# A change to a kernel

A Trainium2 kernel in raw Bass. Each change is traced through the code before it is run; then its result is given, and at the end why.

## The inputs

From the reference program:

~~~python
D_MODEL = 1024
BATCH = 1
SEQ = 512
DEPTH = 1
MLA_HEADS = 8
MLA_NOPE = 64
MLA_ROPE = 32
MLA_V = 64
MLA_QK = MLA_NOPE + MLA_ROPE
MLA_Q_RANK = 384
MLA_KV_RANK = 256
ROPE_THETA = 10000.0
NSA_HEADS = 8
NSA_KV_HEADS = 2
NSA_GROUP = NSA_HEADS // NSA_KV_HEADS
NSA_HEAD_DIM = 64
N_BRANCH = 3
CMP_BLOCK = 32
CMP_STRIDE = 16
CMP_HIDDEN = 128
SEL_BLOCK = 64
SEL_TOP_N = 16
WINDOW = 512
FORCE_SCORE = 1e4
REL_BUCKETS = 32
REL_MAX_DIST = 128
D_FF = 4 * D_MODEL
Q_BLOCK = 128
SEL_Q_BLOCK = 64
EPS = 1e-6
MLA_OUT = MLA_HEADS * MLA_V
NSA_OUT = NSA_HEADS * NSA_HEAD_DIM
MIX_WIDTH = MLA_OUT + NSA_OUT
IN_SPLIT_SIZES = (MLA_Q_RANK, MLA_KV_RANK, MLA_ROPE, NSA_HEADS * NSA_HEAD_DIM,
                  2 * N_BRANCH * NSA_KV_HEADS * NSA_HEAD_DIM, N_BRANCH * NSA_HEADS)
D_IN = sum(IN_SPLIT_SIZES)
kernel_name = "hymba_mla_nsa_hybrid_block"
_drawn_inputs = setup_inputs
def setup_inputs(seed: int = 0) -> dict:
    key = jax.random.key(seed)
    ks = jax.random.split(key, 21)
    L = DEPTH
    def nrm(k, shape, scale):
        return jax.random.normal(k, shape, jnp.float32) * scale
    def gain(k, shape):
        return 1.0 + 0.01 * jax.random.normal(k, shape, jnp.float32)
    return {
        "x": nrm(ks[0], (BATCH, SEQ, D_MODEL), 1.0),
        "ln1_g": gain(ks[1], (L, D_MODEL)),
        "w_in": nrm(ks[2], (L, D_MODEL, D_IN), D_MODEL ** -0.5),
        "mla_cq_norm_g": gain(ks[3], (L, MLA_Q_RANK)),
        "mla_ckv_norm_g": gain(ks[4], (L, MLA_KV_RANK)),
        "mla_w_uq": nrm(ks[5], (L, MLA_Q_RANK, MLA_HEADS * MLA_QK), MLA_Q_RANK ** -0.5),
        "mla_w_ukv": nrm(ks[6], (L, MLA_KV_RANK, MLA_HEADS * (MLA_NOPE + MLA_V)), MLA_KV_RANK ** -0.5),
        "mla_q_gain": gain(ks[7], (L, MLA_QK)),
        "mla_k_gain": gain(ks[8], (L, MLA_QK)),
        "nsa_q_gain": gain(ks[9], (L, NSA_HEAD_DIM)),
        "nsa_k_gain": gain(ks[10], (L, N_BRANCH, NSA_HEAD_DIM)),
        "nsa_cmp_pe": nrm(ks[11], (L, 2, CMP_BLOCK, NSA_HEAD_DIM), 0.1),
        "nsa_cmp_w1": nrm(ks[12], (L, 2, CMP_BLOCK * NSA_HEAD_DIM, CMP_HIDDEN), (CMP_BLOCK * NSA_HEAD_DIM) ** -0.5),
        "nsa_cmp_w2": nrm(ks[13], (L, 2, CMP_HIDDEN, NSA_HEAD_DIM), CMP_HIDDEN ** -0.5),
        "rel_bias": nrm(ks[14], (REL_BUCKETS, NSA_HEADS), 0.5),
        "grp_norm_mla": gain(ks[15], (L, MLA_OUT)),
        "grp_norm_nsa": gain(ks[16], (L, NSA_OUT)),
        "w_o": nrm(ks[17], (L, MIX_WIDTH, D_MODEL), MIX_WIDTH ** -0.5),
        "ln2_g": gain(ks[18], (L, D_MODEL)),
        "w_up": nrm(ks[19], (L, D_MODEL, D_FF), D_MODEL ** -0.5),
        "w_down": nrm(ks[20], (L, D_FF, D_MODEL), D_FF ** -0.5),
    }
def setup_inputs(seed=0):
    import zlib
    import numpy as np
    out = dict(_drawn_inputs(seed))
    spreads = {}
    factors = {'ln1_g': 4.749,
     'mla_cq_norm_g': 8.0,
     'mla_ckv_norm_g': 7.623,
     'mla_q_gain': 8.0,
     'mla_k_gain': 8.0,
     'nsa_q_gain': 8.0,
     'nsa_k_gain': 8.0,
     'grp_norm_mla': 8.0,
     'grp_norm_nsa': 8.0,
     'ln2_g': 7.643}
    for name, (base, spread) in spreads.items():
        noise = np.random.default_rng([zlib.crc32(name.encode()), seed]).standard_normal(out[name].shape)
        drawn = base * np.exp(spread * noise) if base else spread * noise
        out[name] = __import__('jax').numpy.asarray(drawn.astype(out[name].dtype))
    for name, factor in factors.items():
        out[name] = (out[name] * factor).astype(out[name].dtype)
    return out
~~~

## The kernel

This version passes the check below. Parts that the changes do not touch are left out, as marked.

~~~python
from contextlib import ExitStack
import concourse.bass as bass
import numpy as np
from concourse import mybir
F32 = mybir.dt.float32
F32R = mybir.dt.float32r
ALU = mybir.AluOpType
ACT = mybir.ActivationFunctionType
AX = mybir.AxisListType
P = 128
D_MODEL, SEQ, D_FF = 1024, 512, 4096
NT = SEQ // P
KD = D_MODEL // P
HEADS = 8
NOPE, ROPE, QK, VD = 64, 32, 96, 64
Q_RANK, KV_RANK = 384, 256
HD = 64
CMP_BLOCK, CMP_STRIDE, CMP_HIDDEN = 32, 16, 128
N_CMP = SEQ // CMP_STRIDE - 1
NC = 32
# ... lines 21 to 34 left out
RAW, RING = 3, 5
def weight_pieces():
    out = []
    def add(what, count, width, split=True, first=0):
        out.extend((what, i, width, split) for i in range(first, count))
# ... lines 40 to 49 left out
    for half in range(2):
# ... lines 51 to 54 left out
PIECES = weight_pieces()
PIECE_AT = {(what, i): n for n, (what, i, _, _) in enumerate(PIECES)}
# ... lines 57 to 62 left out
class Signal:
# ... lines 64 to 66 left out
    def mark(self, key=0):
        self.count += self.step
        self.known[self.name, key] = self.count
        return self.sem, self.step
    def at(self, key=0):
        return self.sem, self.known.get((self.name, key), self.step)
UNITS = [("mla", t, h) for t in range(NT) for h in range(HEADS)]
N_MLA = len(UNITS)
for _b, _t in (("sel", 3), ("win", 3), ("sel", 2), ("win", 2), ("cmp", 3), ("sel", 1), ("cmp", 2), ("win", 1), ("cmp", 1),
               ("sel", 0), ("win", 0), ("cmp", 0)):
    UNITS += [(_b, _t, h) for h in range(1 if _b == "cmp" else HEADS)]
OUTS = list(dict.fromkeys(u[0:2] for u in UNITS))
QK_ROWS = [(b, t) for b in ("uq", "ukv") for t in range(NT)]
# ... lines 80 to 88 stand in the diff
ROW_END = [unit_of(r, 3) for r in range(len(ROWS))]
DENSE = [("cq", t) for t in range(NT)] + [("ckv", t) for t in range(NT)]
# ... lines 91 to 98 stand in the diff
def last_user(piece):
    what, i, _, _ = PIECES[piece]
# ... lines 101 to 107 stand in the diff
        return (*what, i)
    return (what, NT - 1)
SPLIT_AFTER, SPLIT_AT_UNIT = {}, {}
_early = (("cq", NT - 1), ("ckv", NT - 1), ("uq", NT - 1, 1), ("ukv", NT - 1, 1))
# ... lines 112 to 119 stand in the diff
        SPLIT_AFTER.setdefault(DENSE[DENSE.index(_g) - 1], []).append(_n)
    else:
        SPLIT_AFTER.setdefault(_g, []).append(_n)
def out_of(n):
    return OUTS.index(UNITS[n][0:2])
CONST_AT, _at = {}, 0
for _name, _n in (("ident", P), ("mask", SEQ), ("rope", NT * 64), ("g_q", QK), ("g_k", QK), ("g_nq", HD), ("g_nk", 3 * HD),
# ... lines 127 to 129 left out
    CONST_AT[_name] = (_at, _n)
    _at += _n
CONST_COLS = _at
def build(nc, a, out, known):
    with ExitStack() as ctx:
# ... lines 135 to 150 left out
        act_hi = place("act_hi", KD * SEQ, F32R).rearrange("p (k s) -> p k s", k=KD)
        act_lo = place("act_lo", KD * SEQ, F32R).rearrange("p (k s) -> p k s", k=KD)
# ... lines 153 to 190 left out
        ln_sq = place("ln_sq", D_MODEL, at=r_work + 8192)
# ... lines 192 to 205 left out
        gain_ln2 = place("gain_ln2", D_MODEL, at=r_mv + 4096)
# ... lines 207 to 223 left out
        ss_ln, rs_ln = stat(NT), stat(NT)
# ... lines 225 to 232 left out
        D, T, S, O = banks[0:2], banks[2:4], banks[4:6], banks[6:8]
# ... lines 234 to 239 left out
        gaing_in, gain2_in, y_out = signal("gaing_in", 16), signal("gain2_in", 16), signal("y_out", 16)
        hi_done, lo_done = signal("hi_done"), signal("lo_done")
        piece_used, taps_used = signal("piece_used"), signal("taps_used")
        dense_done, turned = signal("dense_done"), signal("turned")
        scores, half_scored, mixed = signal("scores"), signal("half_scored"), signal("mixed")
        squares, copied, turn_hi = signal("squares"), signal("copied"), signal("turn_hi")
        probs, relu_done, a_hi_done = signal("probs"), signal("relu_done"), signal("a_hi_done")
        act_pt, exp_small = signal("act_pt"), signal("exp_small")
        summed, scaled, turn_lo = signal("summed"), signal("scaled"), signal("turn_lo")
        lows, dve_pt, o_used = signal("lows"), signal("dve_pt"), signal("o_used")
        mixed_last = signal("mixed_last")
        dve_step, x2_done, sq_done, a_lo_done = signal("dve_step"), signal("x2_done"), signal("sq_done"), signal("a_lo_done")
# ... lines 252 to 255 left out
        def bank_of(kind, key):
            return known.get(("bank", kind, key), 0)
        def raw_free(n):
            what, i, _, split = PIECES[n]
            if split:
                return lo_done.at(n)
# ... lines 262 to 268 stand in the diff
                return mixed.at((*what, NT - 1)) if i == UP_HALF // 2 - 1 else piece_used.at(n)
            if i % last < last - 1:
                return piece_used.at(n)
            return dense_done.at(last_user(n))
        def up_bank(half, f):
            return ((S + O) if half == 0 else (D + T))[f % 4]
        def down_banks(half, c):
            return (D + T) if (half + c) % 2 == 0 else (S + O)
# ... lines 277 to 280 left out
        def _(sp):
            for t in range(NT):
                sp.dma_start(x[:, t, :], a["x"][t * P:(t + 1) * P, :]).then_inc(*x_in[t].mark())
            for n, (what, i, width, split) in enumerate(PIECES):
# ... lines 285 to 294 left out
        def _(pool):
# ... lines 296 to 304 left out
            for name, tab in (("g_q", tab_q), ("g_k", tab_k)):
                g = const(name)
                for n, lo, hi in ((0, 0, NOPE), (NOPE, NOPE, QK), (QK, NOPE + 16, QK), (QK + 16, NOPE, NOPE + 16)):
                    w = hi - lo
                    gain = g[:, lo:hi].unsqueeze(1).to_broadcast([P, NT, w])
                    if n == 0:
                        ins = pool.tensor_scalar(tab[:, :, 0:w], gain, 1.0, 1.0, ALU.mult, ALU.mult)
                    else:
                        ins = pool.tensor_tensor(tab[:, :, n:n + w], gain, rope[:, :, n - NOPE:n - NOPE + w], ALU.mult)
                ins.then_inc(*pool_step.mark(name))
            def rsqrt(key, out_, in_, width, after=None):
                pool.tensor_scalar(in_, in_, 1.0 / width, EPS, ALU.mult, ALU.add).then_inc(*pool_step.mark(("ms", key)))
# ... lines 317 to 320 left out
            for t in range(NT):
                pool.wait_ge(*squares.at(("ln1", t)))
# ... lines 323 to 325 left out
            for c, (b, width) in enumerate((("cq", Q_RANK), ("ckv", KV_RANK))):
                for t in range(NT):
                    pool.wait_ge(*squares.at((b, t)))
                    rsqrt((b, t), rs_c[:, c * NT + t:c * NT + t + 1], ss_c[:, c * NT + t:c * NT + t + 1], width)
            def head_rsqrt(name, t):
# ... lines 331 to 333 left out
                if name == "ukv":
                    pool.tensor_scalar(ss, ss, ss_kr[:, t:t + 1], 1.0, ALU.add, ALU.mult).then_inc(*pool_step.mark(("kr", t)))
                    pool.wait_ge(*pool_step.at(("kr", t)))
                rsqrt((name, t), rs, ss, QK)
            def rotate(name, t):
# ... lines 339 to 346 left out
                for lo, src in ((0, NOPE + 16), (16, NOPE)):
                    sin = tab[:, t, QK + lo:QK + lo + 16].unsqueeze(1).to_broadcast([P, HEADS, 16])
                    ins = pool.tensor_tensor(tmp[:, :, lo:lo + 16], row[:, :, src:src + 16], sin, ALU.mult)
                ins.then_inc(*pool_step.mark(("rot", name, t)))
                pool.wait_ge(*pool_step.at(("rot", name, t)))
                pool.wait_ge(*dve_step.at(("gain", name, t)))
                pool.tensor_tensor(fin[:, :, NOPE:QK], fin[:, :, NOPE:QK], tmp, ALU.add).then_inc(*roped.mark((name, t)))
# ... lines 354 to 359 left out
            pool.wait_ge(*dense_done.at(("ukv", NT - 1, 1)))
# ... lines 361 to 367 left out
            pool.wait_ge(*mixed.at(N_MLA - 1))
# ... lines 369 to 373 left out
            pool.dma_start(gain_ln2, a["gain_ln2"]).then_inc(*gain2_in.mark())
            def mix_row_of(g, t):
                pool.wait_ge(*squares.at(("mix", g, t)))
# ... lines 377 to 381 left out
                if i >= 2:
                    pool.wait_ge(*turned.at(("mix", *MIXES[i - 2])))
                pool.wait_ge(*rsqrt_done.at(("mix", g, t)))
# ... lines 385 to 388 left out
            def sum_branches(kind, t):
# ... lines 390 to 392 left out
                pool.tensor_tensor(o_nsa[:, t % 2, :], o_nsa[:, t % 2, :], raw_row[:, PARTS.index((kind, t)) % 2, :], ALU.add).then_inc(*o_summed.mark((kind, t)))
# ... lines 394 to 398 left out
            rsqrt("kc", kc_rs[0:64, :], kc_ss[0:64, :], HD)
            sum_branches("win", 2)
            for t in (3, 2):
                sum_branches("cmp", t)
                mix_row_of(1, t)
            for kind in ("win", "cmp"):
# ... lines 405 to 411 stand in the diff
        def _(act):
            act.dma_start(gain_ln1, a["gain_ln1"]).then_inc(*gain1_in.mark())
            act.dma_start(consts[:, 0:CONST_LOADED], a["consts"]).then_inc(*consts_in.mark())
            act.dma_start(gain_c, a["gain_c"]).then_inc(*gainc_in.mark())
            def split_hi(n):
                m, width = SPLIT_AT[n], PIECES[n][2]
                act.wait_ge(*raw_in[n % RAW].at(n))
                if m >= RING:
                    act.wait_ge(*used_by(SPLITS[m - RING]))
                act.activation(w_hi[:, m % RING, 0:width], raw[:, n % RAW, 0:width], ACT.Copy).then_inc(*hi_done.mark(n))
            def after(group):
                for n in SPLIT_AFTER.get(group, ()):
                    split_hi(n)
            def to_hi(key, dst, cols, width):
                act.wait_ge(*turned.at(key))
                src = TD[bank_of("T", key)][:, 0:cols * width].rearrange("p (k s) -> p k s", k=cols)
                if key[0] == "mix":
                    src = backwards(src)
                act.activation(dst, src, ACT.Copy).then_inc(*turn_hi.mark(key))
            for t in range(NT):
                act.wait_ge(*x_in[t].at())
                if t:
                    act.wait_ge(*squares.at(("ln1", t - 1)))
                act.activation(ln_sq, x[:, t, :], ACT.Square, accum_out=ss_ln[:, t:t + 1]).then_inc(*squares.mark(("ln1", t)))
# ... lines 436 to 442 left out
            for t in range(NT):
                key = ("cq", t)
                act.wait_ge(*dense_done.at(key))
                bank = D[bank_of("D", key)]
                if t:
                    act.wait_ge(*squares.at(("cq", t - 1)))
                act.activation(square[:, 0:Q_RANK], bank[:, 0:Q_RANK], ACT.Square, accum_out=ss_c[:, t:t + 1]).then_inc(*squares.mark(key))
                act.activation(c_row[:, t, 0:Q_RANK], bank[:, 0:Q_RANK], ACT.Copy).then_inc(*copied.mark(key))
                after(key)
            for t in range(NT):
                key = ("ckv", t)
                act.wait_ge(*dense_done.at(key))
                bank = D[bank_of("D", key)]
                act.wait_ge(*squares.at(("ckv", t - 1) if t else ("cq", NT - 1)))
                act.activation(square[:, KV_RANK:KV_RANK + ROPE], bank[:, KV_RANK:KV_RANK + ROPE], ACT.Square, accum_out=ss_kr[:, t:t + 1]).then_inc(*squares.mark(("kr", t)))
                act.activation(square[:, 0:KV_RANK], bank[:, 0:KV_RANK], ACT.Square, accum_out=ss_c[:, NT + t:NT + t + 1]).then_inc(*squares.mark(key))
                act.activation(kr[:, t, :], bank[:, KV_RANK:KV_RANK + ROPE], ACT.Copy).then_inc(*copied.mark(("kr", t)))
                act.activation(c_row[:, t, Q_RANK:], bank[:, 0:KV_RANK], ACT.Copy).then_inc(*copied.mark(key))
                after(key)
                to_hi(("cq", t), c_hi[:, 0:3, t * P:(t + 1) * P], 3, P)
            def turned_out(name, t, half):
                key = (name, t, half)
                act.wait_ge(*turned.at(key))
# ... lines 466 to 468 left out
                dst = m_q[0:QK, t, 4 * half:4 * half + 4, :] if name == "uq" else m_k[0:QK, 4 * half:4 * half + 4, t * P:(t + 1) * P]
                act.activation(dst, src, ACT.Copy).then_inc(*copied.mark(("turned", key)))
            for i, (name, t) in enumerate(QK_ROWS):
# ... lines 472 to 482 left out
                for c in range(2):
                    act.wait_ge(*dense_done.at((name, t, c)))
                    if i:
                        act.wait_ge(*summed.at(QK_ROWS[i - 1]))
                    act.activation(sq[:, 4 * c:4 * c + 4, :], src[c][:, :, 0:n], ACT.Square).then_inc(*squares.mark((name, t, c)))
# ... lines 488 to 497 left out
            def exp_unit(n):
# ... lines 499 to 501 left out
                if n >= 2:
                    act.wait_ge(*turned.at(("p", n - 2)))
                if kind == "cmp":
                    act.activation(p_buf[:, n % 2, 0:nk], s_buf[:, n % 2, 0:nk], ACT.Exp, scale=-1.0).then_inc(*probs.mark(n))
                else:
                    m, d = (h + 8 * out_of(n)) % 16, h + 8 * (out_of(n) % 4)
                    act.activation(p_buf[:, n % 2, 0:nk], s_buf[:, n % 2, 0:nk], ACT.Exp, scale=-1.0,
                                   bias=neg_max[:, m:m + 1], accum_out=den[:, d:d + 1]).then_inc(*probs.mark(n))
            def pt_out(n):
                kind, t, h = UNITS[n]
                nk = 2 * P if kind == "cmp" else (t + 1) * P
                act.wait_ge(*turned.at(("p", n)))
                if n >= 2:
                    act.wait_ge(*mixed.at(n - 2))
                act.activation(pt_buf[:, n % 2, 0:nk], TD[bank_of("T", ("p", n))][:, 0:nk], ACT.Copy).then_inc(*act_pt.mark(n))
            def row_in(key):
                b, t = key
                act.wait_ge(*dense_done.at(key))
# ... lines 520 to 526 left out
                before = (b, t - 1) if t else ("nq", NT - 1) if b == "nkv" else None
                if before:
                    act.wait_ge(*summed.at(before))
# ... lines 530 to 532 left out
                if b == "nq":
                    act.activation(square, bank, ACT.Square).then_inc(*squares.mark(key))
                    act.activation(raw_row[:, j, :], bank, ACT.Copy).then_inc(*copied.mark(key))
                else:
                    src = bank.rearrange("p (b v n) -> p b v n", b=2, v=2)
                    two_b = lambda r: r[:, 0:256].rearrange("p (b n) -> p b n", b=2)
                    act.activation(two_b(square), src[:, :, 0, :], ACT.Square).then_inc(*squares.mark(key))
# ... lines 540 to 557 left out
            def top_taps(t):
                act.wait_ge(*turned.at(("taps", t)))
# ... lines 560 to 563 left out
            def mix_square(g, t):
                src = o_mla[:, t, :] if g == 0 else o_nsa[:, t % 2, :]
                i = MIXES.index((g, t))
                if i:
                    act.wait_ge(*squares.at(("mix", *MIXES[i - 1])))
                act.activation(square, src, ACT.Square, accum_out=ss_mix[:, g * NT + t:g * NT + t + 1]).then_inc(*squares.mark(("mix", g, t)))
# ... lines 570 to 576 left out
            last = len(UNITS)
            for n in range(N_MLA, last + 3):
# ... lines 579 to 592 left out
                if u in (20, 22, 24, 26):
                    t = u // 2 - 10
                    to_hi(("mix", 0, t), act_hi[:, 0:4, t * P:(t + 1) * P], 4, P)
                done = n - 5
                if done >= N_MLA and (done < last) and UNITS[done][0] == "cmp" and UNITS[done][1] > 0:
                    t = UNITS[done][1]
                    act.wait_ge(*o_summed.at(("cmp", t)))
                    mix_square(1, t)
                done = n - 10
                if done >= N_MLA and UNITS[done][0] == "cmp":
                    t = UNITS[done][1]
                    to_hi(("mix", 1, t), act_hi[:, 4:8, t * P:(t + 1) * P], 4, P)
                for m in SPLIT_AT_UNIT.get(n, ()):
# ... lines 606 to 626 stand in the diff
                    act.wait_ge(*dense_done.at(key))
                    if f >= 2 or half:
                        act.wait_ge(*sq_done.at((half, f - 2) if f >= 2 else (0, UP_HALF - 2 + f)))
                    act.activation(relu_b[:, f % 2, :], up_bank(half, f), ACT.Relu).then_inc(*relu_done.mark((half, f)))
                    after(key)
                    act.wait_ge(*sq_done.at((half, f)))
                    act.activation(a_hi[:, f, :], sq_b[:, f % 2, :], ACT.Copy).then_inc(*a_hi_done.mark((half, f)))
                for c in range(2):
                    for i in range(UP_HALF // 2):
                        after(("down", half, c, i))
        @block.vector
        def _(dve):
            def split_lo(n):
                m, width = SPLIT_AT[n], PIECES[n][2]
                dve.wait_ge(*hi_done.at(n))
                dve.tensor_tensor(w_lo[:, m % RING, 0:width], raw[:, n % RAW, 0:width],
                                  w_hi[:, m % RING, 0:width].bitcast(F32), ALU.subtract).then_inc(*lo_done.mark(n))
            def after(group):
                for n in SPLIT_AFTER.get(group, ()):
                    split_lo(n)
            def to_lo(key, dst, hi, cols):
                dve.wait_ge(*turn_hi.at(key))
                src = TD[bank_of("T", key)][:, 0:cols * P].rearrange("p (k s) -> p k s", k=cols)
                if key[0] == "mix":
                    src = backwards(src)
# ... lines 652 to 659 stand in the diff
                    to_lo((name, t, half), act_lo[:, 4 * half:4 * half + 4, t * P:(t + 1) * P],
                          act_hi[:, 4 * half:4 * half + 4, t * P:(t + 1) * P], 4)
            dve.wait_ge(*gain1_in.at())
            for n in SPLITS[:2]:
                split_lo(n)
            ln_rows(0, "ln1", gain_ln1)
            ln_rows(1, "ln1", gain_ln1)
            split_lo(SPLITS[2])
            for t in range(NT):
                ln_lows(t, "ln1")
                if t + 2 < NT:
                    ln_rows(t + 2, "ln1", gain_ln1)
            for n in SPLITS[3:RING]:
                split_lo(n)
            for j in range(4):
                lo, hi = 512 * j, min(512 * (j + 1), VEC)
                dve.wait_ge(*turned.at(("vec", j)))
                dve.tensor_copy(bias_vec[:, lo:hi], TD[bank_of("T", ("vec", j))][0:8, 0:hi - lo]).then_inc(*dve_step.mark(f"vec{j}"))
# ... lines 678 to 695 left out
            def head_sums(name, t):
# ... lines 697 to 700 left out
                dve.wait_ge(*squares.at((name, t, 1)))
                dve.tensor_reduce(ss_row[:, 8 * (t % 2):8 * (t % 2) + 8], qk_sq[:, 0:HEADS * n].rearrange("p (h n) -> p h n", h=HEADS),
                                  AX.X, ALU.add).then_inc(*summed.mark((name, t)))
                after((name, t, 1))
            def head_rows(name, t):
# ... lines 706 to 717 left out
                before = (name, t - 1) if t else ("uq", NT - 1) if name == "ukv" else None
                if before:
                    dve.wait_ge(*turned.at((*before, 1)))
                if t == 0:
                    dve.wait_ge(*pool_step.at("g_q" if name == "uq" else "g_k"))
# ... lines 723 to 731 left out
            def low_unit(n):
# ... lines 733 to 738 left out
                if kind == "cmp":
# ... lines 740 to 742 left out
                    dve.tensor_tensor(s.rearrange("p (g n) -> p g n", g=2), bank[:, 0:256].rearrange("p (g n) -> p g n", g=2),
                                      bias_c[:, t, :, :], ALU.add).then_inc(*dve_step.mark(("c0", t)))
# ... lines 745 to 804 left out
            def nsa_row(key):
# ... lines 806 to 814 left out
                before = (b, t - 2) if t >= 2 else ("nq", NT - 2 + t) if b == "nkv" else None
# ... lines 816 to 826 left out
            def nsa_turned(key):
# ... lines 828 to 830 left out
                dst = (n_q if b == "nq" else n_k)[:, :, t * P:(t + 1) * P]
# ... lines 832 to 875 left out
            def compress(u):
                if u in (1, 3, 5, 7):
                    low_taps(u // 2)
                if u == 4:
                    dve.wait_ge(*turned.at("gt"))
                    dve.tensor_copy(gate_t.rearrange("p (t s) -> p t s", t=NT),
                                    backwards(TD[bank_of("T", "gt")][0:24, :].rearrange("p (t s) -> p t s", t=NT))).then_inc(*dve_step.mark("gt"))
                if u == 6:
                    dve.wait_ge(*turned.at("gates"))
                    dve.tensor_copy(gates, TD[bank_of("T", "gates")][:, 0:NT * 24].rearrange("p (t n) -> p t n", t=NT)).then_inc(*dve_step.mark("gates"))
# ... lines 886 to 888 left out
                if u in (8, 9):
                    g = u - 8
                    dve.wait_ge(*turned.at(("bc", g)))
                    dve.tensor_copy(bias_c[:, :, g, :], TD[bank_of("T", ("bc", g))].rearrange("p (t n) -> p t n", t=NT)).then_inc(*dve_step.mark(("bc", g)))
                if u == 9:
                    dve.wait_ge(*turned.at(("bc", 1)))
                    dve.tensor_copy(tap_planes[:, 4:6, 0:CMP_BLOCK:2], const("pe").rearrange("p (kv l) -> p kv l", kv=2)).then_inc(*dve_step.mark("pe_rows"))
                if u in (14, 18):
                    kv = (u - 14) // 4
                    dve.wait_ge(*turned.at(("hid", kv)))
# ... lines 899 to 901 left out
                    dve.tensor_scalar(z_buf[:, 0, kv, :], bank[:, 0:2 * N_CMP], pe_col[:, kv:kv + 1], None, ALU.add).then_inc(*dve_step.mark(("z", kv)))
                if u in (16, 20):
# ... lines 904 to 906 left out
                    dve.tensor_scalar(e, e, 1.0, None, ALU.add).then_inc(*dve_step.mark(("e1", kv)))
# ... lines 908 to 920 left out
                if u == 22:
                    dve.wait_ge(*turned.at("kc"))
                    bank = TD[bank_of("T", "kc")]
# ... lines 924 to 927 left out
                    dve.tensor_reduce(kc_ss[0:64, :], kc_sq, AX.X, ALU.add).then_inc(*dve_step.mark("kc_ss"))
                if u == 24:
                    dve.wait_ge(*turned.at("vc"))
                    bank = TD[bank_of("T", "vc")]
                    for h in range(4):
                        ps = slice(32 * h, 32 * h + 32)
                        dve.tensor_copy(v_diag[ps, :, HD * h:HD * h + HD], bank[ps, 0:2 * HD].rearrange("p (g n) -> p g n", g=2)).then_inc(*dve_step.mark(("vd", h)))
                if u == 26:
                    dve.wait_ge(*rsqrt_done.at("kc"))
                    dve.scalar_tensor_tensor(kc_sq, kc_row, kc_rs[0:64, :], const("g_nk", 64)[:, 0:HD], ALU.mult, ALU.mult).then_inc(*dve_step.mark("kc2"))
                if u == 28:
                    dve.wait_ge(*turned.at("kcT"))
# ... lines 940 to 950 stand in the diff
                if n - 3 >= N_MLA and n - 3 < last and (n - 3) % 2 == 1:
                    pt_out(n - 3)
                if n < last:
                    low_unit(n)
                compress(n - N_MLA)
                if n - 1 >= N_MLA and n - 1 < last and UNITS[n - 1][0] == "cmp":
                    t, m = UNITS[n - 1][1], out_of(n - 1)
# ... lines 958 to 972 stand in the diff
            dve.wait_ge(*rsqrt_done.at(("mix", 1, 0)))
# ... lines 974 to 995 stand in the diff
                    if f >= 2 or half:
                        dve.wait_ge(*a_lo_done.at((half, f - 2) if f >= 2 else (0, UP_HALF - 2 + f)))
                    dve.tensor_tensor(sq_b[:, f % 2, :], relu_b[:, f % 2, :], relu_b[:, f % 2, :], ALU.mult).then_inc(*sq_done.mark((half, f)))
                    after(("up", half, f))
                    dve.wait_ge(*a_hi_done.at((half, f)))
                    dve.tensor_tensor(a_lo[:, f, :], sq_b[:, f % 2, :], a_hi[:, f, :].bitcast(F32), ALU.subtract).then_inc(*a_lo_done.mark((half, f)))
                for c in range(2):
                    for i in range(UP_HALF // 2):
                        after(("down", half, c, i))
                    for t in range(NT):
                        dve.wait_ge(*mixed.at(("down", half, c, t)))
                        xs = x[:, t, 512 * c:512 * c + 512]
                        if half:
                            dve.wait_ge(*x2_done.at(("part", c, t)))
                        done = y_done.mark((t, c)) if half else x2_done.mark(("part", c, t))
                        dve.tensor_tensor(xs, down_banks(half, c)[t], xs, ALU.add).then_inc(*done)
        @block.tensor
        def _(pe):
            bank_users = {"D": [], "T": []}
            def take(kind, key, freed_by):
                users = bank_users[kind]
                if len(users) >= 2:
                    sig, k = users[-2]
                    pe.wait_ge(*sig.at(k))
                known["bank", kind, key] = len(users) % 2
                users.append((sig_key := freed_by))
                return (D if kind == "D" else T)[(len(users) - 1) % 2]
            def three(dst, act_cols, n, w_cols, start, stop):
                a_h, a_l = act_cols
                w_h, w_l = w_cols
                pe.matmul(dst, a_h, w_h, start=start, stop=False)
                pe.matmul(dst, a_h, w_l, start=False, stop=False)
                return pe.matmul(dst, a_l, w_h, start=False, stop=stop)
            def piece(what, i):
                n = PIECE_AT[what, i]
                pe.wait_ge(*lo_done.at(n))
                m = SPLIT_AT[n] % RING
                return w_hi[:, m, :], w_lo[:, m, :]
            def used(ins, what, i):
                ins.then_inc(*piece_used.mark(PIECE_AT[what, i]))
            def turn(key, tiles, freed_by, kind="T", step=P):
# ... lines 1037 to 1039 left out
                for i, tile in enumerate(tiles):
                    k, m = tile.shape
                    ins = pe.transpose(bank[0:m, i * step:i * step + k], tile, ident[0:k, 0:k])
                ins.then_inc(*turned.mark(key))
            def turn_ln(name, t):
                pe.wait_ge(*scaled.at((name, t)))
                for half in range(2):
                    turn((name, t, half), [ln_row[:, t % 2, (4 * half + k) * P:(4 * half + k + 1) * P] for k in range(4)],
                         (turn_lo, (name, t, half)))
            def project(block_, t, pieces=range(4)):
# ... lines 1050 to 1053 left out
                dst = D[known["bank", "D", key]][:, 0:n]
                if block_ == "cq":
                    pe.wait_ge(*turn_lo.at(("ln1", t, 1)))
                for i in pieces:
                    h, l = piece(block_, i)
                    for j in range(2):
                        k = 2 * i + j
                        ins = three(dst, (act_hi[:, k, t * P:(t + 1) * P], act_lo[:, k, t * P:(t + 1) * P]), n,
# ... lines 1062 to 1064 left out
                if pieces[-1] == 3:
                    ins.then_inc(*dense_done.mark(key))
            def expand(name, t, c):
                k0, kn, w = (0, 3, 4 * QK) if name == "uq" else (3, 2, 4 * (NOPE + VD))
                key = (name, t, c)
                dst = take("D", key, (copied, key))[:, 0:w]
                pe.wait_ge(*turn_lo.at(("cq" if name == "uq" else "ckv", t)))
                for k in range(kn):
                    h, l = piece(name, k)
                    ins = three(dst, (c_hi[:, k0 + k, t * P:(t + 1) * P], c_lo[:, k0 + k, t * P:(t + 1) * P]), w,
# ... lines 1075 to 1077 left out
                ins.then_inc(*dense_done.mark(key))
# ... lines 1079 to 1087 left out
            for j in range(4):
                lo, hi = 512 * j, min(512 * (j + 1), VEC)
                bank = take("T", ("vec", j), (dve_step, f"vec{j}"))
                pe.matmul(bank[0:8, 0:hi - lo], const("rel", 33), onehot[:, lo:hi], start=True, stop=True).then_inc(*turned.mark(("vec", j)))
# ... lines 1092 to 1107 left out
            def score_unit(n):
# ... lines 1109 to 1113 left out
                if kind == "mla":
                    if h % 4 == 0:
                        pe.wait_ge(*copied.at(("turned", ("ukv", t, h // 4))))
                    ins = pe.matmul(bank[:, 0:nk], m_q[0:QK, t, h, :], m_k[0:QK, h, 0:nk], start=True, stop=True)
                elif kind == "cmp":
                    for h in range(HEADS):
# ... lines 1120 to 1123 left out
                        ins = pe.matmul(bank[:, NC * h:NC * h + NC], n_q[ps, h % 4, t * P:(t + 1) * P], k_cmp[ps, :], start=True, stop=True)
                else:
                    ps = slice(64 * (h // 4), 64 * (h // 4) + 64)
                    ins = pe.matmul(bank[:, 0:nk], n_q[ps, h % 4, t * P:(t + 1) * P], n_k[ps, int(kind == "win"), 0:nk], start=True, stop=True)
                ins.then_inc(*scores.mark(n))
# ... lines 1129 to 1133 left out
            def mix_unit(n):
# ... lines 1135 to 1141 left out
                if kind == "cmp":
                    for g in range(2):
                        ins = pe.matmul(bank[:, 256 * g:256 * g + 256], pt_buf[:, n % 2, g * P:(g + 1) * P], v_diag[:, g, :], start=True, stop=True)
                else:
                    for j in range(t + 1):
                        v = m_v[:, j, h * VD:(h + 1) * VD] if kind == "mla" else \
                            n_v[:, j, int(kind == "win"), HD * (h // 4):HD * (h // 4) + HD]
                        ins = pe.matmul(bank[:, 64 * h:64 * h + 64], pt_buf[:, n % 2, j * P:(j + 1) * P], v, start=j == 0, stop=j == t)
                ins.then_inc(*mixed.mark(n))
# ... lines 1151 to 1171 left out
            def hidden(kv, quarter):
# ... lines 1173 to 1178 left out
                for i in range(4 * (quarter % 2), 4 * (quarter % 2) + 4):
# ... lines 1180 to 1182 left out
                    ins = pe.matmul(bank[:, 0:3 * N_CMP], w, tok, start=lp == 0, stop=lp == 15)
                if quarter == 1:
                    ins.then_inc(*taps_used.mark(n))
                if quarter == 3:
                    ins.then_inc(*turned.mark(("hid", kv)))
# ... lines 1188 to 1191 left out
            def compress(u):
# ... lines 1193 to 1202 left out
                if u in (7, 8):
                    g = u - 7
                    pe.wait_ge(*biasc_in.at(HEADS - 1))
                    turn(("bc", g), [bias_ct[:, g, t * P:(t + 1) * P] for t in reversed(range(NT))], (dve_step, ("bc", g)), kind="D")
# ... lines 1207 to 1210 left out
                if u == 21:
                    pe.wait_ge(*dve_step.at("hid_k"))
                    bank = take("T", "kc", (dve_step, "kc0"))
                    pe.matmul(bank[0:64, 0:HD], hid_k, const("w2")[:, 0:HD], start=True, stop=True).then_inc(*turned.mark("kc"))
                if u == 23:
                    pe.wait_ge(*dve_step.at(("hid_v", 1)))
                    bank = take("T", "vc", (dve_step, ("vd", 3)))
                    for g in range(2):
                        ins = pe.matmul(bank[:, g * HD:(g + 1) * HD], hid_v[:, g, :, :].rearrange("p h c -> p (h c)"), const("w2")[:, HD:], start=True, stop=True)
                    ins.then_inc(*turned.mark("vc"))
                if u in (19, 21, 23, 25):
                    turn_mix(0, (u - 19) // 2)
# ... lines 1223 to 1246 stand in the diff
                if n < last:
                    if UNITS[n] == ("cmp", NT - 1, 0):
                        pe.wait_ge(*dve_step.at("k_cmp"))
                    score_unit(n)
                compress(n - N_MLA)
                if n - 2 >= N_MLA and n - 2 < last:
                    turn_unit(n - 2)
                if n - 4 >= N_MLA and n - 4 < last:
                    mix_unit(n - 4)
# ... lines 1256 to 1268 stand in the diff
                for f in range(UP_HALF):
                    if f >= 4:
                        pe.wait_ge(*relu_done.at((half, f - 4)))
                    elif half:
                        pe.wait_ge(*x2_done.at(("part", 0, f)))
                    dst = up_bank(half, f)
                    h, l = piece(("up", half), f)
                    for k in range(KD):
                        ws = slice(k * P, (k + 1) * P)
                        pe.matmul(dst, h[:, ws], act_hi[:, k, :], start=k == 0, stop=False)
                        pe.matmul(dst, h[:, ws], act_lo[:, k, :], start=False, stop=False)
                        ins = pe.matmul(dst, l[:, ws], act_hi[:, k, :], start=False, stop=k == KD - 1)
                    ins.then_inc(*dense_done.mark(("up", half, f)))
                for c in range(2):
                    for i in range(UP_HALF // 2):
                        h, l = piece(("down", half, c), i)
                        for t in range(NT):
                            dst = down_banks(half, c)[t]
                            if i == 0 and (half or c):
                                if c == 1:
                                    pe.wait_ge(*relu_done.at((half, UP_HALF - 4 + t)))
                                else:
                                    pe.wait_ge(*x2_done.at(("part", 1, t)))
                            for j in range(2):
# ... lines 1293 to 1295 left out
                                ins = three(dst, (a_hi[:, f, t * P:(t + 1) * P], a_lo[:, f, t * P:(t + 1) * P]), 512,
                                            (h[:, j * 512:(j + 1) * 512], l[:, j * 512:(j + 1) * 512]), f == 0, f == UP_HALF - 1)
                            if i == UP_HALF // 2 - 1:
                                ins.then_inc(*mixed.mark(("down", half, c, t)))
# ... lines 1300 to 1310 left out
    half = ROPE // 2
# ... lines 1312 to 1320 left out
    return np.eye(P, dtype=np.float32), mask, rope.reshape(P, -1), onehot
def kernel(**inputs):
    import concourse.bacc as bacc
    from concourse.bass_utils import run_bass_kernel_spmd
    v = {k: np.asarray(x) for k, x in inputs.items()}
    rows = lambda *gs: np.ascontiguousarray(np.broadcast_to(np.concatenate([g.reshape(-1) for g in gs])[None, :], (P, sum(g.size for g in gs))))
    chunks = lambda w: w.reshape(-1, P, w.shape[1]).transpose(1, 0, 2)
    w_in, w_up, w_down, w_o = v["w_in"][0], v["w_up"][0], v["w_down"][0], v["w_o"][0]
    weights = np.zeros((len(PIECES), P, 1024), np.float32)
    for n, (what, i, width, _) in enumerate(PIECES):
        if what in IN_BLOCKS:
            block = np.concatenate([w_in[:, lo:lo + m] for lo, m in IN_BLOCKS[what]], axis=1)
            part = chunks(block[2 * i * P:2 * (i + 1) * P])
        elif what in ("uq", "ukv"):
            part = v["mla_w_" + what][0][i * P:(i + 1) * P]
# ... lines 1336 to 1342 stand in the diff
        else:
            f = what[1] * UP_HALF + 2 * i
            part = chunks(w_down[f * P:(f + 2) * P, 512 * what[2]:512 * (what[2] + 1)])
        weights[n, :, 0:width] = part.reshape(P, width)
    ident, mask, rope, onehot = shape_constants()
    pe = v["nsa_cmp_pe"][0].reshape(2, CMP_BLOCK // 2, P).transpose(2, 0, 1).reshape(P, -1)
# ... lines 1349 to 1352 left out
    arrays = {
        "x": v["x"][0], "weights": weights, "consts": consts, "onehot": onehot, "rel_bias": v["rel_bias"],
        "gain_ln1": rows(v["ln1_g"]), "gain_c": rows(v["mla_cq_norm_g"], v["mla_ckv_norm_g"]),
        "gain_grp": rows(v["grp_norm_mla"], v["grp_norm_nsa"]), "gain_ln2": rows(v["ln2_g"]),
    }
    arrays = {k: np.ascontiguousarray(x) for k, x in arrays.items()}
    known = {}
    for _ in range(2):
        nc = bacc.Bacc("TRN2", target_bir_lowering=False, num_devices=1)
        ins = {k: nc.dram_tensor(k, x.shape, mybir.dt.from_np(x.dtype), kind="ExternalInput").ap() for k, x in arrays.items()}
# ... lines 1363 to 1366 left out
~~~

## The check

Each version is built for the chip and then run in the instruction-level simulator with its race detector on. The run must end, and the outputs must be finite and agree with the reference within bounds. A version can fail by a data race, a semaphore race, a deadlock, NaN or inf, wrong values, a read of memory that it has not written, or a refusal by the build. The simulator fills memory that was never written with NaN and refuses most reads of bytes that still belong to an earlier tile.

## Change 1, to the kernel above

~~~diff
--- before.py
+++ after.py
@@ -80,9 +80,10 @@
 TURN_AT = {2: QK_ROWS[-2], 5: QK_ROWS[-1]}
 PARTS = [o for o in OUTS if o[0] in ("win", "cmp")]
 MIXES = [(0, t) for t in range(NT)] + [(1, t) for t in reversed(range(NT))]
-WO_AT = {44: (3, 0), 46: (3, 1), 48: (3, 2), 50: (3, 3), 53: (2, 0), 55: (2, 1), 57: (2, 2), 58: (2, 3),
-         62: (1, 0), 63: (1, 1), 64: (1, 2), 66: (1, 3)}
-WO_ADD = {51: 3, 59: 2, 67: 1}
+WO_START = {(0, t): 28 + 4 * t for t in range(NT)} | {(1, 3): 46, (1, 2): 53, (1, 1): 62}
+WO_AT = {u + 2 * c + j: (g, t, c, j) for (g, t), u in WO_START.items() for c in range(2) for j in range(2)}
+WO_LAST = {0: NT - 1, 1: 0}
+WO_SPLIT = {0: 1, 1: 3, 2: 5, 3: 7, 4: 9, 5: 42, 6: 44, 7: 46}
 ROWS = [(b, t) for b in ("nq", "nkv", "cmp") for t in range(NT)]
 def unit_of(row, piece_):
     return 2 * (4 * row + piece_) // 3
@@ -91,8 +92,7 @@
 DENSE += [("uq", t, c) for t in range(NT) for c in range(2)]
 DENSE += [("ukv", t, c) for t in range(NT) for c in range(2)]
 DENSE += [("nq", t) for t in range(NT)] + [("nkv", t) for t in range(NT)] + [("cmp", t) for t in range(NT)]
-WO = [(0, t) for t in reversed(range(NT))] + [(1, t) for t in range(NT)]
-DENSE += [("wo", c, t) for c, t in WO]
+DENSE += [("wo", *WO_AT[u][0:3]) for u in sorted(WO_AT) if WO_AT[u][3]] + [("wo", 1, 0, c) for c in range(2)]
 for _h in range(2):
     DENSE += [("up", _h, f) for f in range(UP_HALF)]
     DENSE += [("down", _h, c, i) for c in range(2) for i in range(UP_HALF // 2)]
@@ -101,7 +101,7 @@
     if what in ("uq", "ukv"):
         return (what, NT - 1, 1)
     if what == "wo":
-        return ("wo", i // 4, 0 if i < 4 else NT - 1)
+        return ("wo", i // 4, WO_LAST[i // 4], i // 2 % 2)
     if what[0] == "up":
         return (*what, i)
     if what[0] == "down":
@@ -112,8 +112,10 @@
 for _m, _n in enumerate(SPLITS[RING:]):
     _g = last_user(SPLITS[_m])
     _what = PIECES[_n][0]
-    if _what == "wo" and PIECES[_n][1] < RING:
-        SPLIT_AT_UNIT.setdefault(N_MLA + 1 + 2 * PIECES[_n][1], []).append(_n)
+    if _what == "wo":
+        SPLIT_AT_UNIT.setdefault(N_MLA + WO_SPLIT[PIECES[_n][1]], []).append(_n)
+    elif _g == ("wo", 0, NT - 1, 1):
+        SPLIT_AT_UNIT.setdefault(N_MLA + 58, []).append(_n)
     elif _g in (("nq", NT - 1), ("nkv", NT - 1)):
         SPLIT_AT_UNIT.setdefault(1 + unit_of(ROWS.index(_g), PIECES[SPLITS[_m]][1]), []).append(_n)
     elif _g in _early:
@@ -262,7 +264,7 @@
             return turned.at(("hid", i // 2)) if i % 2 else taps_used.at(n)
         def used_by(n):
             what, i, _, _ = PIECES[n]
-            last = {"uq": Q_RANK // P, "ukv": KV_RANK // P}.get(what, 4)
+            last = {"uq": Q_RANK // P, "ukv": KV_RANK // P, "wo": 2}.get(what, 4)
             if what[0] == "up":
                 return dense_done.at((*what, i))
             if what[0] == "down":
@@ -405,7 +407,7 @@
                 sum_branches(kind, 1)
             mix_row_of(1, 1)
             mix_row_of(1, 0)
-            for t in range(NT):
+            for t in reversed(range(NT)):
                 pool.wait_ge(*squares.at(("ln2", t)))
                 rsqrt(("ln2", t), rs_ln[:, t:t + 1], ss_ln[:, t:t + 1], D_MODEL)
         @block.scalar
@@ -606,21 +608,24 @@
                     split_hi(m)
             act.wait_ge(*o_used.at(("cmp", 0)))
             mix_square(1, 0)
+            def ln_square(t):
+                act.wait_ge(*x2_done.at((1, t, 1)))
+                if t < NT - 1:
+                    act.wait_ge(*squares.at(("ln2", t + 1)))
+                act.activation(ln_sq, x[:, t, :], ACT.Square, accum_out=ss_ln[:, t:t + 1]).then_inc(*squares.mark(("ln2", t)))
+            def ln_his(t):
+                for half in range(2):
+                    to_hi(("ln2", t, half), act_hi[:, 4 * half:4 * half + 4, t * P:(t + 1) * P], 4, P)
+            for t in (3, 2, 1):
+                ln_square(t)
             to_hi(("mix", 1, 0), act_hi[:, 4:8, 0:P], 4, P)
-            after(("wo", 0, 0))
-            for t in range(NT):
-                act.wait_ge(*x2_done.at((1, t)))
-                if t:
-                    act.wait_ge(*squares.at(("ln2", t - 1)))
-                act.activation(ln_sq, x[:, t, :], ACT.Square, accum_out=ss_ln[:, t:t + 1]).then_inc(*squares.mark(("ln2", t)))
-                if t < NT - 1:
-                    after(("wo", 1, t))
-                if t:
-                    for half in range(2):
-                        to_hi(("ln2", t - 1, half), act_hi[:, 4 * half:4 * half + 4, (t - 1) * P:t * P], 4, P)
-            for half in range(2):
-                to_hi(("ln2", NT - 1, half), act_hi[:, 4 * half:4 * half + 4, (NT - 1) * P:], 4, P)
-            after(("wo", 1, NT - 1))
+            ln_his(3)
+            after(("wo", 1, 0, 0))
+            ln_his(2)
+            ln_square(0)
+            ln_his(1)
+            ln_his(0)
+            after(("wo", 1, 0, 1))
             for half in range(2):
                 for f in range(UP_HALF):
                     key = ("up", half, f)
@@ -652,8 +657,9 @@
                 dve.tensor_tensor(dst, src, hi.bitcast(F32), ALU.subtract).then_inc(*turn_lo.mark(key))
             def ln_rows(t, name, gain):
                 dve.wait_ge(*rsqrt_done.at((name, t)))
-                if t >= 2:
-                    dve.wait_ge(*turned.at((name, t - 2, 1)))
+                before = t - 2 if name == "ln1" else t + 2
+                if before in range(NT):
+                    dve.wait_ge(*turned.at((name, before, 1)))
                 dve.scalar_tensor_tensor(ln_row[:, t % 2, :], x[:, t, :], rs_ln[:, t:t + 1], gain, ALU.mult, ALU.mult).then_inc(*scaled.mark((name, t)))
             def ln_lows(t, name):
                 for half in range(2):
@@ -940,11 +946,12 @@
                     bank = TD[bank_of("T", "kcT")]
                     dve.tensor_copy(k_cmp[0:64, :], bank[0:64, 0:NC]).then_inc(*dve_step.mark("k0"))
                     dve.tensor_copy(k_cmp[64:128, :], bank[0:64, NC:2 * NC]).then_inc(*dve_step.mark("k_cmp"))
-            def residual(c, t):
-                key = ("wo", c, t)
-                dve.wait_ge(*dense_done.at(key))
+            def residual(g, t, c):
+                dve.wait_ge(*dense_done.at(("wo", g, t, c)))
+                if g:
+                    dve.wait_ge(*x2_done.at((0, t, c)))
                 xs = x[:, t, 512 * c:512 * c + 512]
-                dve.tensor_tensor(xs, D[bank_of("D", key)], xs, ALU.add).then_inc(*x2_done.mark((c, t)))
+                dve.tensor_tensor(xs, D[bank_of("D", ("wo", g, t, c))], xs, ALU.add).then_inc(*x2_done.mark((g, t, c)))
             last = len(UNITS)
             dve.wait_ge(*bias_in.at())
             for n in range(N_MLA, last + 5):
@@ -958,15 +965,15 @@
                     dve.wait_ge(*probs.at(n - 1))
                     dve.tensor_reduce(den[:, 8 * (m % 4):8 * (m % 4) + 8], p_buf[:, (n - 1) % 2, 0:256].rearrange("p (h c) -> p h c", h=HEADS),
                                       AX.X, ALU.add).then_inc(*dve_step.mark(("den", t)))
-                for m in SPLIT_AT_UNIT.get(n, ()):
-                    split_lo(m)
-                if n - N_MLA in WO_ADD:
-                    residual(0, WO_ADD[n - N_MLA])
+                if WO_AT.get(n - N_MLA - 1, (0,))[-1] == 1:
+                    residual(*WO_AT[n - N_MLA - 1][0:3])
                 done = n - 5
                 if done >= N_MLA and done < last:
                     kind, t, h = UNITS[done]
                     if kind == "cmp" or h == HEADS - 1:
                         out_row(kind, t)
+                for m in SPLIT_AT_UNIT.get(n, ()):
+                    split_lo(m)
                 done = n - 11
                 if done >= N_MLA and done < last and UNITS[done][0] == "cmp":
                     mix_lows(1, UNITS[done][1])
@@ -974,22 +981,20 @@
             dve.wait_ge(*turned.at(("mix", 1, 2)))
             dve.scalar_tensor_tensor(mix_row[:, 1, :], o_nsa[:, 0, :], rs_mix[:, NT:NT + 1], gain_grp[:, 512:1024],
                                      ALU.mult, ALU.mult).then_inc(*mixed_last.mark())
+            dve.wait_ge(*gain2_in.at())
+            ln_rows(3, "ln2", gain_ln2)
             mix_lows(1, 0)
-            dve.wait_ge(*gain2_in.at())
-            after(("wo", 0, 0))
-            residual(0, 0)
-            for t in range(NT):
-                residual(1, t)
-                if t < NT - 1:
-                    after(("wo", 1, t))
-                if t:
-                    ln_rows(t - 1, "ln2", gain_ln2)
-                if t >= 2:
-                    ln_lows(t - 2, "ln2")
-            ln_lows(NT - 2, "ln2")
-            ln_rows(NT - 1, "ln2", gain_ln2)
-            ln_lows(NT - 1, "ln2")
-            after(("wo", 1, NT - 1))
+            ln_lows(3, "ln2")
+            after(("wo", 1, 0, 0))
+            ln_rows(2, "ln2", gain_ln2)
+            ln_rows(1, "ln2", gain_ln2)
+            residual(1, 0, 0)
+            residual(1, 0, 1)
+            ln_lows(2, "ln2")
+            ln_rows(0, "ln2", gain_ln2)
+            ln_lows(1, "ln2")
+            ln_lows(0, "ln2")
+            after(("wo", 1, 0, 1))
             for half in range(2):
                 for f in range(UP_HALF):
                     dve.wait_ge(*relu_done.at((half, f)))
@@ -1223,24 +1228,22 @@
                 if u == 27:
                     pe.wait_ge(*dve_step.at("kc2"))
                     turn("kcT", [kc_sq], (dve_step, "k_cmp"))
-            def project_out(c, t, pieces=range(4)):
-                key = ("wo", c, t)
-                if pieces[0] == 0:
-                    take("D", key, (x2_done, (c, t)))
-                    if c == 0:
-                        pe.wait_ge(*turn_lo.at(("mix", 0, t)))
-                        pe.wait_ge(*turn_lo.at(("mix", 1, t)))
+            def project_out(g, t, c, j):
+                key = ("wo", g, t, c)
+                if j == 0:
+                    take("D", key, (x2_done, (g, t, c)))
+                    pe.wait_ge(*turn_lo.at(("mix", g, t)))
                 dst = D[known["bank", "D", key]]
-                for i in pieces:
-                    h, l = piece("wo", 4 * c + i)
-                    for j in range(2):
-                        k = 2 * i + j
-                        ins = three(dst, (act_hi[:, k, t * P:(t + 1) * P], act_lo[:, k, t * P:(t + 1) * P]), 512,
-                                    (h[:, j * 512:(j + 1) * 512], l[:, j * 512:(j + 1) * 512]), k == 0, k == KD - 1)
-                    if i < 3 and key == last_user(PIECE_AT["wo", 4 * c]):
-                        used(ins, "wo", 4 * c + i)
-                if pieces[-1] == 3:
+                i = 4 * g + 2 * c + j
+                h, l = piece("wo", i)
+                for k in range(2):
+                    chunk = 4 * g + 2 * j + k
+                    ins = three(dst, (act_hi[:, chunk, t * P:(t + 1) * P], act_lo[:, chunk, t * P:(t + 1) * P]), 512,
+                                (h[:, k * 512:(k + 1) * 512], l[:, k * 512:(k + 1) * 512]), j == 0 and k == 0, j == 1 and k == 1)
+                if j:
                     ins.then_inc(*dense_done.mark(key))
+                elif t == WO_LAST[g]:
+                    used(ins, "wo", i)
             last = len(UNITS)
             pe.wait_ge(*dve_step.at(("turned", ROWS[7])))
             for n in range(N_MLA, last + 10):
@@ -1256,13 +1259,13 @@
                 if n - 9 >= N_MLA and n - 9 < last and UNITS[n - 9][0] == "cmp":
                     turn_mix(1, UNITS[n - 9][1])
                 if n - N_MLA in WO_AT:
-                    t, i = WO_AT[n - N_MLA]
-                    project_out(0, t, [i])
-            for c, t in WO[NT - 1:]:
-                project_out(c, t)
-                if c and t:
-                    turn_ln("ln2", t - 1)
-            turn_ln("ln2", NT - 1)
+                    project_out(*WO_AT[n - N_MLA])
+            turn_ln("ln2", 3)
+            for c in range(2):
+                for j in range(2):
+                    project_out(1, 0, c, j)
+            for t in (2, 1, 0):
+                turn_ln("ln2", t)
             for t in range(NT):
                 pe.wait_ge(*turn_lo.at(("ln2", t, 1)))
             for half in range(2):
@@ -1336,7 +1339,8 @@
         elif what == "w1":
             part = chunks(v["nsa_cmp_w1"][0, i // 2, 8 * P * (i % 2):8 * P * (i % 2 + 1)])
         elif what == "wo":
-            part = chunks(w_o[2 * (i % 4) * P:2 * (i % 4 + 1) * P, 512 * (i // 4):512 * (i // 4 + 1)])
+            k, c = 4 * (i // 4) + 2 * (i % 2), i // 2 % 2
+            part = chunks(w_o[k * P:(k + 2) * P, 512 * c:512 * (c + 1)])
         elif what[0] == "up":
             f = what[1] * UP_HALF + i
             part = chunks(w_up[:, f * P:(f + 1) * P])
~~~

### Trace

1. The diff, hunk by hunk.
 - Schedule: `WO_START` and `WO_AT` split the output projection by group g (0 MLA, 1 NSA); keys become (g, t, c, j). `WO_SPLIT` gives the unit of each `wo` split.
 - `DENSE`, `last_user`, `used_by`: `wo` keys become ("wo", g, t, c), with two pieces per group and column half.
 - Split placement: all `wo` pieces go by unit; the piece that follows ("wo",0,3,1) goes at unit 58.
 - Pool: ln2 rsqrt order becomes 3, 2, 1, 0.
 - ACT tail: squares of ln2 3, 2, 1 run early, and `ln_sq` and `act_hi` writes are reordered.
 - DVE: `ln_rows` takes a new predecessor; `residual(g, t, c)` adds twice into `x`; `split_lo` moves below `out_row`; the tail is reordered.
 - PE: `project_out(g, t, c, j)` uses D banks; the tail is reordered.
 - Host: the `wo` piece layout changes.

2. Units. After 32 MLA units: sel3 0–7, win3 8–15, sel2 16–23, win2 24–31, cmp3 32, sel1 33–40, cmp2 41, win1 42–49, cmp1 50, sel0 51–58, win0 59–66, cmp0 67. `last` is 100. `WO_AT` covers 28–43 (group 0), 46–49, 53–56 and 62–65. No key collides. (1,0) is left to the tail, four calls.

3. Do host layout and consumption agree? The kernel takes `i = 4 * g + 2 * c + j` and chunks `4 * g + 2 * j + k`. The host takes `4 * (i // 4) + 2 * (i % 2)` and `c = i // 2 % 2`. For i=6: g=1, c=1, j=0, chunk 4 on both sides. For i=3: chunk 2, c=1 on both. `to_hi` puts mix 0 in chunks 0:4 and mix 1 in 4:8. Start is only at j=0, k=0, and stop at j=1, k=1, so each group has four chunks in its own D bank. The sum over g is formed in `x` by two adds. Values agree.

4. Are operands ready? Group 0: turns are at 19–25 and `to_hi` at 20–26, before unit 28; a wait on `turn_lo.at(("mix", g, t))` closes it anyway. Mix (1,3): PE turn at 41, ACT at 42, `mix_lows` at DVE 43, use at 46. (1,2): lows at 52, use at 53. (1,1): lows at 61, use at 62. The DVE iterations that supply these do not wait on the later PE projection.

5. Weight ring of 5. Pieces 0–4 split at units 1, 3, 5, 7, 9, the old units. Piece 5 at 42 reuses piece 0, whose `used` is at t=`WO_LAST[0]`=3, j=0, PE unit 40. Piece 6 at 44 needs `dense_done` of (0,3,0), unit 41. Piece 7 at 46 needs piece 2, unit 42. The first up piece at 58 needs (0,3,1), unit 43. Consumers: piece 5 at 47, 6 at 48, 7 at 49, each after its split. Up pieces 1 and 2 follow ("wo",1,0,0); 3 and 4 follow ("wo",1,0,1). Slot order is ascending on ACT and DVE. Piece 4 is marked at t=0 because `WO_LAST[1]` is 0. Where w1 pieces interleave in `PIECES` is left out.

6. D banks. `take` waits on the second-last user. Key at 28 finishes at 29, DVE adds at iteration 30; the take at 32 needs that add. At 40 the take needs (0,2,0), added at 38. If `turn_mix` also takes D (its body is left out), a take at 41 waits on (0,2,1), added at 40, and the take at 42 waits on (0,3,0), added at DVE 42. DVE waits only on PE unit n-1 for these adds. No cycle.

7. Is the double add to `x` ordered? The Trainium skill, on VectorE, warns that its DRAIN does not make a same-engine read-after-write safe. The line `dve.wait_ge(*x2_done.at((0, t, c)))` waits for the group 0 write. `ln_square(t)` waits only on (1,t,1); that cumulative count includes (1,t,0). Closed.

8. Tail deadlock check, in issue order.
 - DVE: mixed_last, rows 3, mix lows (1,0), lows 3, splits, rows 2, rows 1, residual (1,0,0) and (1,0,1), lows 2, rows 0, lows 1, lows 0, splits.
 - ACT: squares 3, 2, 1, hi of mix (1,0), his 3, splits, his 2, square 0, his 1, his 0, splits.
 - PE: turn mix (1,0), turn 3, four projections, turns 2, 1, 0.
 Square 1 needs (1,1,1), added at DVE 66, before the tail. Pool then yields rsqrt 3, after rsqrt of mix (1,0). PE turn 3 needs rows 3; its banks need the `pt_out` copies of earlier users. Projection needs mix lows (1,0), which DVE runs straight after rows 3. The split on ACT needs piece 4 used and `dense_done` (1,0,0), both ahead on PE and independent of DVE's blocked split. (1,0,0) needs the add of (1,1,1), done. DVE then adds both residuals before lows 2. Turn 2 needs lows 3; square 0 follows his 2 and needs (1,0,1), already added; rows 0 needs rsqrt 0 and `turned` (2,1). Turn 1 needs lows 2; turn 0 needs rows 0 and lows 1, which needs his 1. The chain runs out.

9. `ln_row` slots: t=3 and 2 have no predecessor in range; t=1 waits turned (3,1), t=0 waits (2,1). For ln1, `before` is t-2 as it was. Rows read `x` and `rs_ln` behind `rsqrt_done`, itself behind squares and `x2_done`.

10. Does an early ln2 write hit `act_hi` columns still read? `ln_his(3)` waits `turned`, which follows projections (0,3) and (1,3); row 3 was scaled only after (1,3,1) was added. The skill's TensorE page says matmuls start and complete in program order. His 0 comes after both (1,0) halves were consumed. Disjoint t columns cover the rest.

11. Leaving the phase: `turn_lo` of all (t,1) is still awaited before up. D banks are free for down half 0: rows 0 depends on square 0, which waits for `x2_done` (1,0,1). The removed waits on old residual keys have no remaining printed reader.

12. Aliasing: `ln_sq` sits at r_work + 8192 and is now written while mix row (1,0) is still being turned; `ln_row` likewise. Does it overlap `mix_row`, `o_nsa` or `square`? Those placements are left out, so this stays undecided. The printed waits `o_used` (cmp, 0) and `rsqrt_done` (mix, 1, 0) put the other attention work behind them.

13. Weighing: layout, ring, banks, `x` adds and the tail all close. The riskiest access is the early ln2 writes beside the last mix row; for `act_hi`, `act.wait_ge(*turned.at(key))` closes it, while for `ln_sq` and `ln_row` only unseen placement could break it. The forecast is a pass.

Verdict before the run: it passes the check (chance of passing: 74 in 100).

### Result

The version passed the check.

## Why change 1 passed

A near version deadlocked:

~~~text
DeadlockException: Deadlock detected!
simulate(): machine quiescent with 9 timeline(s) still parked — deadlock:
  Core 0: ACT waits for PL, PL waits for DVE, DVE waits for ACT.
  Core 0: ACT is stuck at I-1377 (EventSemaphore, just before kernel.py:571): o_summed (Sem149) is 3 and must be >= 4. PL I-596 (TensorTensor, kernel.py:395) would add 1, but PL is stuck at it; 2 more instructions would add to it.
  Core 0: PL is stuck at I-596 (TensorTensor, kernel.py:395): dve_step (Sem141) is 110 and must be >= 114. DVE I-2729 (TensorScalarPtr, kernel.py:777) would add 1, but comes 2 instructions after I-2726, where DVE is stuck; 30 more instructions would add to it.
[cut]
~~~

From that version to this one:

~~~diff
--- before.py
+++ after.py
@@ -966,6 +966,4 @@
                     dve.tensor_reduce(den[:, 8 * (m % 4):8 * (m % 4) + 8], p_buf[:, (n - 1) % 2, 0:256].rearrange("p (h c) -> p h c", h=HEADS),
                                       AX.X, ALU.add).then_inc(*dve_step.mark(("den", t)))
-                for m in SPLIT_AT_UNIT.get(n, ()):
-                    split_lo(m)
                 if WO_AT.get(n - N_MLA - 1, (0,))[-1] == 1:
                     residual(*WO_AT[n - N_MLA - 1][0:3])
@@ -975,4 +973,6 @@
                     if kind == "cmp" or h == HEADS - 1:
                         out_row(kind, t)
+                for m in SPLIT_AT_UNIT.get(n, ()):
+                    split_lo(m)
                 done = n - 11
                 if done >= N_MLA and done < last and UNITS[done][0] == "cmp":
~~~

The easiest place to break was the split of `wo` piece 7, which `WO_SPLIT` puts at unit 46. There `done = n - 5` is `N_MLA + 41`, which is `("cmp", 2, 0)`.

In that iteration ACT first meets `act.wait_ge(*o_summed.at(("cmp", t)))` before `mix_square(1, t)`, and only afterwards `split_hi(m)`. Pool's `sum_branches` feeds that wait and itself waits for steps of DVE, very likely those of `out_row`, whose body is left out. DVE calls `out_row` for unit 41 in the same iteration.

The near version ran `split_lo(m)` before `out_row`. DVE then sat, likely at `dve.wait_ge(*hi_done.at(n))`, with ACT's increment behind the `o_summed` wait. The message prints the ring: ACT waits for PL, PL for DVE, DVE for ACT, with `o_summed` at 3 of 4 and `dve_step` at 110 of 114.

Here `out_row(kind, t)` precedes `split_lo(m)`, so DVE's steps precede its wait. The rule comes from the code and the message: each engine's issue order must leave no cycle of waits.

The starting kernel had `split_lo` first too. Its `wo` splits by unit were at 1, 3, 5, 7 and 9, while the conflict needs 37, 46 or 55. Units 42, 44 and 58 here are clear of it.

The trace in hindsight. The forecast rested on steps 3 and 5 to 8, which check the layout, the weight ring, the D banks, the adds into `x` and the tail.

The deciding spot was passed over. Step 1 lists "`split_lo` moves below `out_row`", and no later step follows it. Step 5 places piece 7 at 46 and checks that piece 2 is used and that piece 7 is consumed later, but it does not notice that ACT meets the `o_summed` wait for unit 41 before that split.

Step 12 rested on left-out placements. The pass settles for the simulator that `ln_sq` and `ln_row` cause no reported race or wrong value; a chip run was not run.

To carry over. When a two-engine handoff is moved to new loop iterations, list what each engine does before it in that same iteration, and check that the first engine's earlier waits do not depend on work the second engine issues after its own wait.
